# A change to a kernel

A Trainium2 kernel in raw Bass. Each change is traced through the code before it is run; then its result is given, and at the end why.

## The inputs

From the reference program:

~~~python
D_MODEL = 1024
BATCH = 1
SEQ = 256
DEPTH = 2
GRID_W = 64
CTX_LEN = 256
N_HEADS = 8
N_KV_HEADS = 2
HEAD_DIM = 64
GROUP = N_HEADS // N_KV_HEADS
ATTN_W = N_HEADS * HEAD_DIM
KV_W = N_KV_HEADS * HEAD_DIM
CONV_W = D_MODEL // 2
CONV_K = 3
WINDOW = 128
BLOCK = 128
D_FF = 2816
ROPE_THETA = 10000.0
EPS = 1e-6
N_MOD = 9
NEG_INF = -1e30
PROJ_SIZES = (ATTN_W, KV_W, KV_W, CONV_W, CONV_W, CONV_W, D_MODEL, D_MODEL)
PROJ_W = ATTN_W + 2 * KV_W + 3 * CONV_W + 2 * D_MODEL
kernel_name = 'hybrid_dit_gqa_sink_shortconv_macaron'
_drawn_inputs = setup_inputs
def setup_inputs(seed: int = 0) -> dict:
    key = jax.random.key(seed)
    ks = jax.random.split(key, 20)
    def nrm(k, shape, scale):
        return jax.random.normal(k, shape, jnp.float32) * scale
    return {
        'x': nrm(ks[0], (BATCH, SEQ, D_MODEL), 1.0),
        'c': nrm(ks[1], (BATCH, D_MODEL), 1.0),
        'ctx': nrm(ks[2], (BATCH, CTX_LEN, D_MODEL), 1.0),
        'c_ctx': nrm(ks[3], (D_MODEL,), 1.0),
        'w_ada': nrm(ks[4], (DEPTH, D_MODEL, N_MOD * D_MODEL), 0.5 * D_MODEL ** -0.5),
        'b_ada': nrm(ks[5], (DEPTH, N_MOD * D_MODEL), 0.02),
        'norm_w': 1.0 + nrm(ks[6], (DEPTH, 3, D_MODEL), 0.02),
        'ffn1_wi': nrm(ks[7], (DEPTH, D_MODEL, 2 * D_FF), D_MODEL ** -0.5),
        'ffn1_wo': nrm(ks[8], (DEPTH, D_FF, D_MODEL), D_FF ** -0.5),
        'w_in': nrm(ks[9], (DEPTH, D_MODEL, PROJ_W), D_MODEL ** -0.5),
        'conv_w': nrm(ks[10], (DEPTH, CONV_K, CONV_W), CONV_K ** -0.5),
        'sink': nrm(ks[11], (DEPTH, N_HEADS), 0.5),
        'w_oa': nrm(ks[12], (DEPTH, ATTN_W, D_MODEL), ATTN_W ** -0.5),
        'w_ob': nrm(ks[13], (DEPTH, CONV_W, D_MODEL), CONV_W ** -0.5),
        'w_out': nrm(ks[14], (DEPTH, D_MODEL, D_MODEL), D_MODEL ** -0.5),
        'ffn2_wi': nrm(ks[15], (DEPTH, D_MODEL, 2 * D_FF), D_MODEL ** -0.5),
        'ffn2_wo': nrm(ks[16], (DEPTH, D_FF, D_MODEL), D_FF ** -0.5),
        'final_norm_w': 1.0 + nrm(ks[17], (D_MODEL,), 0.02),
    }
def setup_inputs(seed=0):
    import zlib
    import numpy as np
    out = dict(_drawn_inputs(seed))
    spreads = {}
    factors = {'ctx': 3.357, 'norm_w': 4.582, 'sink': 8.0, 'final_norm_w': 2.88}
    for name, (base, spread) in spreads.items():
        noise = np.random.default_rng([zlib.crc32(name.encode()), seed]).standard_normal(out[name].shape)
        drawn = base * np.exp(spread * noise) if base else spread * noise
        out[name] = __import__('jax').numpy.asarray(drawn.astype(out[name].dtype))
    for name, factor in factors.items():
        out[name] = (out[name] * factor).astype(out[name].dtype)
    return out
~~~

## The kernel

This version passes the check below. Parts that the changes do not touch are left out, as marked.

~~~python
from contextlib import ExitStack
import numpy as np
import concourse.bass as bass
from concourse import mybir
P = 128
F32 = mybir.dt.float32
F32R = mybir.dt.float32r
ALU = mybir.AluOpType
ACT = mybir.ActivationFunctionType
AX_X = mybir.AxisListType.X
D = 1024
DC = D // P
SEQ = 256
CTX = 256
TOK = SEQ + CTX
DEPTH = 2
NMOD = 9
HEADS, KV_HEADS, HD = 8, 2, 64
ATTN_W, KV_W, CONV_W = HEADS * HD, KV_HEADS * HD, D // 2
CC = CONV_W // P
CONV_K = 3
WINDOW = 128
GRID_W = 64
DFF = 2816
FC = DFF // P
GROUPS = FC // 2
EPS = 1e-6
SCALE = HD ** -0.5
NEG = -1e30
Q0 = 0
K0 = ATTN_W
B0 = ATTN_W + 2 * KV_W
C0 = B0 + CONV_W
U0 = C0 + CONV_W
GA0 = U0 + CONV_W
GB0 = GA0 + D
RING = 4
PIECE = 8 * P
V_NORM, V_CONV, V_FIN, V_C = 0, 48, 72, 80
V_BADA = 96
NVEC = V_BADA + DEPTH * NMOD * DC
def shape_constants():
    d = np.arange(P) % HD
    t = np.arange(SEQ)
    pos = np.where((d < HD // 2)[:, None], (t // GRID_W)[None, :], (t % GRID_W)[None, :]).astype(np.float32)
    inv = (np.float32(10000.0) ** (-(d % (HD // 4)).astype(np.float32) / np.float32(HD // 4))).astype(np.float32)
    ang = (pos * inv[:, None]).astype(np.float32)
    rot = np.zeros((P, P))
    for i in range(P):
        if i % (HD // 2) < HD // 4:
            rot[i + HD // 4, i] = -1.0
        else:
            rot[i - HD // 4, i] = 1.0
    q, k = np.arange(P)[:, None], np.arange(P)[None, :]
    return np.concatenate([np.cos(ang), np.sin(ang), rot, np.eye(P), np.full((P, P), 1.0 / D),
                           np.where(k <= q, 0.0, NEG), np.where(k >= q, 0.0, NEG)], axis=1).astype(np.float32)
N_CONST = 2 * SEQ + 5 * P
WI_P, WO_P, OA_P, OB_P, OUT_P = 4 * GROUPS, FC, CC, CC, DC
UNITS = ["kv", "q0", "q1", "c0", "u0", "b0", "c1", "u1", "b1"] + [f"g{i}" for i in range(8)]
PROJ_P = 2 * len(UNITS)
ACT_UNITS = [u for u, k in enumerate(UNITS) if k[0] in "qkcg"]
DVE_UNITS = [u for u, k in enumerate(UNITS) if k[0] in "ub"]
def piece_plan():
    first, n, ways = {}, 0, []
    for l in range(DEPTH):
        for name, count in (("wi1", WI_P), ("wo1", WO_P), ("proj", PROJ_P), ("oa", OA_P), ("ob", OB_P),
                            ("out", OUT_P), ("wi2", WI_P), ("wo2", WO_P)):
            first[name, l] = n
            ways += [4 if name == "proj" and 2 <= j < 6 else 2 if name == "oa" else 1 for j in range(count)]
            n += count
    at, loaded = [0] * RING, []
    for j, w in enumerate(ways):
        at[j % RING] += 16 * w
        loaded.append(at[j % RING])
    return first, loaded, n
FIRST, LOADED, PIECES = piece_plan()
ADA_IN_FFN = {0: (2, 7, 1), 1: (9, 9, 0)}
HEAD0 = 8
STEP_HEAD = [b + 4 * r for b in range(4) for r in range(2)]
def bank_of(m):
    return (m + 4) % 8
def build(nc, x, c, ctx, c_ctx, w_ada, b_ada, norm_w, ffn1_wi, ffn1_wo, w_in, conv_w, sink, w_oa, w_ob, w_out,
          ffn2_wi, ffn2_wo, final_norm_w, consts, out):
    stack = ExitStack()
    with stack:
        def sb(name, shape, dt=F32):
            return stack.enter_context(nc.sbuf_tensor(name, shape, dt))
        def sem(name):
            return stack.enter_context(nc.semaphore(name))
        X = sb("X", [P, DC, TOK])
        hH = sb("hH", [P, DC, TOK], F32R)
        hL = sb("hL", [P, DC, TOK], F32R)
        raw = sb("raw", [P, RING, PIECE])
        wH = sb("wH", [P, RING, PIECE], F32R)
        wL = sb("wL", [P, RING, PIECE], F32R)
        T = sb("T", [P, 4, TOK])
        cst = sb("cst", [P, N_CONST])
        VT = sb("VT", [P, NVEC])
        mod = sb("mod", [P, DEPTH * NMOD, DC, 2])
        normA = sb("normA", [P, 3 * DEPTH, DC, 2])
        gateH = sb("gateH", [P, 3 * DEPTH, DC, 2])
        cact = sb("cact", [P, 2, DC])
        sinkP = sb("sinkP", [P, DEPTH * HEADS])
        sinkN = sb("sinkN", [P, DEPTH * HEADS])
        epsT = sb("epsT", [P, 1])
        root = sb("root", [P, 2, 8])
        stat = sb("stat", [P, 6, 4])
        with ExitStack() as r:
            adaA = r.enter_context(nc.sbuf_tensor("adaA", [P, 2, D], F32))
            with ExitStack() as s:
                GH = s.enter_context(nc.sbuf_tensor("GH", [P, FC, TOK], F32R))
                GL = s.enter_context(nc.sbuf_tensor("GL", [P, FC, TOK], F32R))
            with ExitStack() as s:
                s.enter_context(nc.sbuf_tensor("hidden_front", [P, FC - 4, TOK], F32))
                rowS = s.enter_context(nc.sbuf_tensor("rowS", [P, TOK], F32))
                s.enter_context(nc.sbuf_tensor("hidden_mid", [P, 3 + FC - 4, TOK], F32))
                adaB = s.enter_context(nc.sbuf_tensor("adaB", [P, 2, D], F32))
            with ExitStack() as s:
                s.enter_context(nc.sbuf_tensor("before_squares", [P, 36, TOK], F32))
                sqT = s.enter_context(nc.sbuf_tensor("sqT", [P, 4, TOK], F32))
            with ExitStack() as s:
                def mb(name, shape, dt=F32):
                    return s.enter_context(nc.sbuf_tensor(name, shape, dt))
                QH = mb("QH", [P, 4, TOK], F32R)
                QL = mb("QL", [P, 4, TOK], F32R)
                KH = mb("KH", [P, TOK], F32R)
                KL = mb("KL", [P, TOK], F32R)
                V32 = mb("V32", [P, TOK])
                VH = mb("VH", [P, 4, P], F32R)
                VL = mb("VL", [P, 4, P], F32R)
                YH = mb("YH", [P, CC, TOK], F32R)
                YL = mb("YL", [P, CC, TOK], F32R)
                GA = mb("GA", [P, DC, TOK])
                PTH = mb("PTH", [P, 3, TOK], F32R)
                PTL = mb("PTL", [P, 3, TOK], F32R)
                with ExitStack() as s2:
                    GB = s2.enter_context(nc.sbuf_tensor("GB", [P, DC, TOK], F32))
                cC = mb("cC", [P, 2, TOK])
                cU = mb("cU", [P, 2, 2, SEQ + 2])
                cY = mb("cY", [P, 2, TOK])
                ropeT = mb("ropeT", [P, 2, SEQ])
            with ExitStack() as s:
                xin = s.enter_context(nc.sbuf_tensor("xin", [P, 4, D], F32))
                vin = s.enter_context(nc.sbuf_tensor("vin", [P, 3, P], F32))
                ada0a = s.enter_context(nc.sbuf_tensor("ada0a", [P, 4, D], F32))
                s.enter_context(nc.sbuf_tensor("around_rows", [P, 9, P], F32))
                ada0b = s.enter_context(nc.sbuf_tensor("ada0b", [P, 8, D], F32))
            with ExitStack() as s:
                yout = s.enter_context(nc.sbuf_tensor("yout", [P, 2, D], F32))
        ps = [stack.enter_context(nc.psum_tensor(f"ps{i}", [P, TOK], F32)) for i in range(8)]
        cosT, sinT = cst[:, 0:SEQ], cst[:, SEQ:2 * SEQ]
        o = 2 * SEQ
        ada0 = [ada0a[:, k] for k in range(4)] + [ada0b[:, k] for k in range(8)] + [xin[:, k] for k in range(4)]
        ada = [adaA[:, 0], adaA[:, 1], adaB[:, 0], adaB[:, 1]]
        rotM, ident, meanM, mask0, mask1 = (cst[:, o + j * P:o + (j + 1) * P] for j in range(5))
        loaded = [sem(f"loaded{i}") for i in range(RING)]
        hi_done = sem("hi_done")
        lo_done = sem("lo_done")
        w_used = sem("w_used")
        in_vec, in_x, in_c, in_sink = sem("in_vec"), sem("in_x"), sem("in_c"), sem("in_sink")
        ada0_loaded = [sem(f"ada0_loaded{i}") for i in range(4)]
        ada_loaded = [sem(f"ada_loaded{i}") for i in range(4)]
        ada_used = sem("ada_used")
        bank5_zero = sem("bank5_zero")
        row_out = sem("row_out")
        ada_T = sem("ada_T")
        ada_part = sem("ada_part")
        ada_out = sem("ada_out")
        vec_T, vec_out, c_silu = sem("vec_T"), sem("vec_out"), sem("c_silu")
        x_T = sem("x_T")
        x_ready = sem("x_ready")
        sq_done = sem("sq_done")
        sq_four = sem("sq_four")
        sq_pair = sem("sq_pair")
        mean_mm = sem("mean_mm")
        rms = sem("rms")
        rms_diag = sem("rms_diag")
        rms_row = sem("rms_row")
        hp_done = sem("hp_done")
        h_hi, h_lo = sem("h_hi"), sem("h_lo")
        a_out, g_silu = sem("a_out"), sem("g_silu")
        g_prod, g_hi, g_lo = sem("g_prod"), sem("g_hi"), sem("g_lo")
        acc_mm = sem("acc_mm")
        oa_out, ob_out, ob_sum = sem("oa_out"), sem("ob_out"), sem("ob_sum")
        m_hi, m_lo = sem("m_hi"), sem("m_lo")
        proj_act, proj_dve = sem("proj_act"), sem("proj_dve")
        rope_mm, rope_done, q_hi, q_lo = sem("rope_mm"), sem("rope_done"), sem("q_hi"), sem("q_lo")
        v_T, v_hi, v_lo = sem("v_T"), sem("v_hi"), sem("v_lo")
        y_hi, y_lo = sem("y_hi"), sem("y_lo")
        s_mm, s_max, p_exp, p_norm = sem("s_mm"), sem("s_max"), sem("p_exp"), sem("p_norm")
        pt_mm, pt_hi, pt_lo = sem("pt_mm"), sem("pt_hi"), sem("pt_lo")
        pv_mm, o_hi, o_lo = sem("pv_mm"), sem("o_hi"), sem("o_lo")
        vec_step = sem("vec_step")
        fin_ready, fin_T, fin_out, stored = sem("fin_ready"), sem("fin_T"), sem("fin_out"), sem("stored")
        def wait(eng, s, v):
            if not isinstance(v, int) or v > 0:
                eng.wait_ge(s, v)
        T_AFTER = [TOK, TOK, TOK, TOK, TOK, SEQ, SEQ]
        T_NORM = [TOK, TOK, TOK, TOK, TOK, SEQ, SEQ]
        def halves(t):
            return t // SEQ
        def x_count(r, m):
            n = sum(DC * (1 if q == 0 else halves(T_AFTER[q])) for q in range(r))
            return n + (m + 1) * (1 if r == 0 else halves(T_AFTER[r]))
        def h_count(v, m):
            return sum(DC * halves(T_NORM[q]) for q in range(v)) + (m + 1) * halves(T_NORM[v])
        def tiles(l):
            return 3 if l == 0 else 2
        def tile_count(l, s, j):
            return (0 if l == 0 else 8 * 3) + s * tiles(l) + j + 1
        def wait_chunk(eng, l, name, m):
            idx = ("wo1", "oa", "ob", "out", "wo2").index(name)
            if m < DC - 1:
                eng.wait_ge(acc_mm, (DC - 1) * (5 * l + idx) + m + 1)
            else:
                pieces = {"wo1": WO_P, "oa": OA_P, "ob": OB_P, "out": OUT_P, "wo2": WO_P}[name]
                eng.wait_ge(w_used, FIRST[name, l] + pieces)
        squares = [T[:, m] for m in range(4)] + [sqT[:, m] for m in range(4)]
        SUM_TILES = (0, 4, 6)
        BUSY = (5, 6, 8)
        block = stack.enter_context(nc.Block())
        @block.sync
        def _(sp):
# ... lines 224 to 227 left out
            sp.dma_start(vin[88:96, 0, :], c_ctx.rearrange("(k p) -> k p", p=P)).then_inc(in_vec, 16)
            for l in range(DEPTH):
                sp.dma_start(vin[0:NMOD * DC, 1 + l, :],
                             b_ada[l].rearrange("(k p) -> k p", p=P)).then_inc(in_vec, 16)
# ... lines 232 to 235 left out
            def first_ada(h):
                for kk, dst in enumerate((ada0a[:], ada0b[:, 0:4]) if h == 0 else (ada0b[:, 4:8], xin[:])):
                    for j in range(2):
                        sp.dma_start(dst[:, :, j * TOK:(j + 1) * TOK],
                                     w_ada[0].rearrange("(k p) n -> p k n", p=P)[:, 4 * kk:4 * kk + 4,
                                                                                 j * D + h * TOK:j * D + (h + 1) * TOK]
                                     ).then_inc(ada0_loaded[2 * h + kk], 16)
            first_ada(0)
            def slot_free(n0, j, i=0):
                if isinstance(i, int):
                    wait(sp, lo_done, n0 + j + 4 * i - RING + 1)
                else:
                    sp.wait_ge(lo_done, i * 4 + (n0 + j - RING + 1))
            def load_columns(n0, j, src, kh, col, i=0):
                slot_free(n0, j, i)
                s = (n0 + j) % RING
                sp.dma_start(raw[:, s, :].rearrange("p (k n) -> p k n", k=4),
                             src.rearrange("(k p) n -> p k n", p=P)[:, 4 * kh:4 * kh + 4, bass.ds(col, 2 * P)]
                             ).then_inc(loaded[s], 16)
            def load_rows(n0, j, src, k, i=0):
                slot_free(n0, j, i)
                s = (n0 + j) % RING
                sp.dma_start(raw[:, s, :], src[bass.ds(k * P, P), :]).then_inc(loaded[s], 16)
            def ffn_loads(l, name, wi, wo):
                n0 = FIRST["wi" + name, l]
                def group(i, half):
                    for j in range(2 * half, 2 * half + 2):
                        load_columns(n0, j, wi, half, i * (2 * P) + (j % 2) * DFF, i)
# ... lines 264 to 271 left out
                n0 = FIRST["wo" + name, l]
                with sp.Fori(0, FC // RING) as i:
                    for j in range(RING):
                        load_rows(n0, j, wo, i * RING + j, i)
                for j in range(FC // RING * RING, FC):
                    load_rows(n0, j, wo, j)
            for l in range(DEPTH):
                ffn_loads(l, "1", ffn1_wi[l], ffn1_wo[l])
                n0 = FIRST["proj", l]
# ... lines 281 to 315 left out
        def _(pool):
            def load_ada(mi, k, base, i=None):
                l, j = mi
                need = 4 * base + k // 2 - 1
                if i is None:
                    wait(pool, ada_used, need)
                    src = w_ada[l, k * P:(k + 1) * P, j * D:(j + 1) * D]
                else:
                    pool.wait_ge(ada_used, i * 4 + need)
                    src = w_ada[l, k * P:(k + 1) * P, bass.ds(i * D + j * D, D)]
                pool.dma_start(ada[k % 4], src).then_inc(ada_loaded[k % 4], 16)
            def add_squares(v):
                t = T_NORM[v]
                for i, (m, k) in enumerate(((0, 1), (2, 3), (0, 2))):
                    if i < 2:
                        pool.wait_ge(sq_done, DC * v + k + 1)
                    else:
                        pool.wait_ge(sq_four, 3 * v + 2)
                    nc.gpsimd.tensor_tensor(squares[m][:, 0:t], squares[m][:, 0:t], squares[k][:, 0:t], ALU.add
                                            ).then_inc(sq_four, 1)
# ... lines 336 to 352 left out
        def _(pe):
            mm = nc.tensor.matmul
            def triple(dst, wa, wb, ra, rb, start, stop, group_check=True):
                kw = {} if group_check else {"skip_group_check": True}
                mm(dst, wa, ra, start=start, stop=False, **kw)
                mm(dst, wa, rb, start=False, stop=False, **kw)
                return mm(dst, wb, ra, start=False, stop=stop, **kw)
# ... lines 360 to 379 left out
            def ada_turn(base, i=None):
                pe.wait_ge(row_out, base + 1 if i is None else i + (base + 1))
                if i is None:
                    wait(pe, ada_out, base)
                else:
                    pe.wait_ge(ada_out, i + base)
                for q in range(4):
                    last = nc.tensor.transpose(ps[6][:, q * P:(q + 1) * P], rowS[:, q * P:(q + 1) * P], ident)
                last.then_inc(ada_T, 1)
# ... lines 389 to 412 left out
            def rows_piece(n0, j, k, ra, rb, t, start, stop, i=0, bank_wait=None):
                s = (n0 + j) % RING
                pe.wait_ge(lo_done, i * 4 + (n0 + j + 1))
                for m in range(DC):
                    if bank_wait is not None:
                        bank_wait(m)
                    last = triple(ps[bank_of(m)][:, 0:t], wH[:, s, m * P:(m + 1) * P], wL[:, s, m * P:(m + 1) * P],
                                  ra[:, bass.ds(k, 1), 0:t].rearrange("p a t -> p (a t)") if not isinstance(k, int) else ra[:, k, 0:t],
                                  rb[:, bass.ds(k, 1), 0:t].rearrange("p a t -> p (a t)") if not isinstance(k, int) else rb[:, k, 0:t],
# ... lines 422 to 425 left out
            def last_rows(n0, k, ra, rb, t):
                pe.wait_ge(lo_done, n0 + k + 2)
                for m in range(DC):
                    for kk in (k, k + 1):
                        s = (n0 + kk) % RING
                        ws = slice(m * P, (m + 1) * P)
                        last = triple(ps[bank_of(m)][:, 0:t], wH[:, s, ws], wL[:, s, ws], ra[:, kk, 0:t], rb[:, kk, 0:t],
                                      False, kk == k + 1, False)
                    if m < DC - 1:
                        last.then_inc(acc_mm, 1)
                last.then_inc(w_used, 2)
            def keep_busy(n):
                for _ in range(n):
                    mm(ps[7][:, 0:P], ident, cst[:, 0:P], start=True, stop=True, skip_group_check=True)
# ... lines 440 to 455 left out
            def spread_roots(v):
                t = T_NORM[v]
                for hf in range(halves(t)):
                    cs = slice(hf * SEQ, (hf + 1) * SEQ)
                    pe.wait_ge(rms_diag, sum(T_NORM[:v]) // P + 2 * (hf + 1))
                    mm(ps[4][:, cs], meanM, T[:, 2, cs], start=True, stop=True, skip_group_check=True
                       ).then_inc(rms_row, 1)
                if v < 6:
                    keep_busy(BUSY[2])
            def norm_pe(v):
                mean_squares(v)
                spread_roots(v)
            def ffn(f, v):
# ... lines 469 to 513 left out
                def bank_wait(m):
                    if m == 4:
                        pe.wait_ge(a_out, 2 * GROUPS * (f + 1))
                    if m == 6:
                        pe.wait_ge(g_silu, 2 * GROUPS * (f + 1))
                pe.wait_ge(g_lo, 2 * GROUPS * (f + 1) - 2)
                for j in range(RING):
                    rows_piece(n0, j, j, GH, GL, t, j == 0, False, bank_wait=bank_wait if j == 0 else None)
                with pe.Fori(1, FC // RING) as i:
                    for j in range(RING):
                        rows_piece(n0, j, i * RING + j, GH, GL, t, False, False, i)
                pe.wait_ge(g_lo, 2 * GROUPS * (f + 1))
                last_rows(n0, FC - 2, GH, GL, t)
            def rope(l, bi):
                o = (bi + 1) % 5
                pe.wait_ge(proj_act, 26 * l + (1 if bi == 4 else 3 + bi))
                if o >= 2:
                    pe.wait_ge(rope_done, 5 * l + o - 1)
                mm(ps[4 + o % 2][:, 0:SEQ], rotM, T[:, min(bi, 3), 0:SEQ], start=True, stop=True).then_inc(rope_mm, 1)
            def unit_banks_free(l, u):
                if u >= 2:
                    p = u - 2
                    if p in ACT_UNITS:
                        pe.wait_ge(proj_act, 26 * l + 2 * ACT_UNITS.index(p) + 2)
                    else:
                        pe.wait_ge(proj_dve, 8 * l + 2 * DVE_UNITS.index(p) + 2)
# ... lines 540 to 555 left out
            def transpose_probs(l, s):
                for j in range(tiles(l)):
                    pe.wait_ge(p_norm, tile_count(l, s, j))
                    for q in range(4):
                        src = T[:, j, q * P:(q + 1) * P] if j < 2 else \
                            T[:, 2, (q % 2) * CTX + (q // 2) * P:(q % 2) * CTX + (q // 2 + 1) * P]
                        last = nc.tensor.transpose(ps[4 + j][:, q * P:(q + 1) * P], src, ident)
                    last.then_inc(pt_mm, 1)
            def weigh_values(l, s):
# ... lines 565 to 567 left out
                for kb in range(4):
                    ks = slice(kb * P, (kb + 1) * P)
                    last = triple(ps[7][:, 0:SEQ].rearrange("p (t q) -> p t q", t=2), VH[:, kb, :], VL[:, kb, :],
                                  PTH[:, 0:2, ks], PTL[:, 0:2, ks], kb == 0, kb == 3)
                if l == 0:
                    for kb in range(2):
                        ks = slice(kb * CTX, (kb + 1) * CTX)
                        last = triple(ps[7][:, SEQ:TOK], VH[:, 2 + kb, :], VL[:, 2 + kb, :],
                                      PTH[:, 2, ks], PTL[:, 2, ks], kb == 0, kb == 1)
                last.then_inc(pv_mm, 1)
            def mixers(l):
# ... lines 579 to 604 left out
                def oa_bank(m):
                    if m == 0:
                        pe.wait_ge(o_lo, 8 * (l + 1))
                        pe.wait_ge(proj_act, 26 * (l + 1))
                for k in range(4):
                    rows_piece(FIRST["oa", l] + k, 0, k, QH, QL, t, k == 0, k == 3, bank_wait=oa_bank if k == 0 else None)
                def ob_bank(m):
                    pe.wait_ge(oa_out, 8 * l + m + 1)
# ... lines 613 to 615 left out
                def out_bank(m):
                    pe.wait_ge(ob_out, 8 * l + m + 1)
# ... lines 618 to 625 left out
            nc.tensor.transpose(ps[6][:, 0:96], vin[0:96, 0, :], ident[0:96, 0:96])
            for l in range(DEPTH):
                last = nc.tensor.transpose(ps[6][:, 96 + 72 * l:96 + 72 * (l + 1)], vin[0:72, 1 + l, :],
                                           ident[0:72, 0:72])
# ... lines 630 to 644 left out
            ada_turn(0)
            for l in range(DEPTH):
                ffn(2 * l, 3 * l)
                norm_pe(3 * l + 1)
# ... lines 649 to 658 left out
        def _(act):
            av = nc.scalar.activation
            def hi(n0, j=0, i=0):
                s = (n0 + j) % RING
                if n0 + j >= PIECES and isinstance(i, int):
                    return
                if isinstance(i, int):
                    act.wait_ge(loaded[s], LOADED[n0 + j + 4 * i])
                    wait(act, w_used, n0 + j + 4 * i - RING + 1)
                else:
                    act.wait_ge(loaded[s], i * 16 + LOADED[n0 + j])
                    act.wait_ge(w_used, i * 4 + (n0 + j - RING + 1))
                av(wH[:, s, :], raw[:, s, :], ACT.Copy).then_inc(hi_done, 1)
            def roots_act(v):
                t = T_NORM[v]
                for m in range(DC):
                    act.wait_ge(x_ready, x_count(v, m))
                    av(squares[m][:, 0:t], X[:, m, 0:t], ACT.Square).then_inc(sq_done, 1)
                act.wait_ge(mean_mm, v + 1)
                nb = 2 * t // P
                av(root[:, 0, 0:nb], ps[4][:, 0:nb], ACT.Sqrt, bias=epsT[:, 0:1]).then_inc(rms, 1)
            def shift_act(v, n0):
                t = T_NORM[v]
                shift = 9 * (v // 3) + 3 * (v % 3)
                for m in range(DC):
                    for hf in range(halves(t)):
                        c0 = h_count(v, m) - halves(t) + hf + 1
                        cs = slice(hf * SEQ, (hf + 1) * SEQ)
                        act.wait_ge(hp_done, c0)
                        av(hH[:, m, cs], T[:, m % 2, cs], ACT.Identity, bias=mod[:, shift, m, hf:hf + 1]).then_inc(h_hi, 1)
                    if m == 3:
                        hi(n0 + 2)
                    if m == 6:
                        hi(n0 + 3)
            def silu_evac(f, t, i):
# ... lines 694 to 698 left out
                for b in range(2):
                    act.wait_ge(g_prod, i * 2 + (2 * GROUPS * f + b + 1))
                    if static:
                        dst = GH[:, 2 * i + b, 0:t]
                    else:
                        dst = GH[:, bass.ds(i * 2 + b, 1), 0:t].rearrange("p a t -> p (a t)")
                    av(dst, T[:, 2 + b, 0:t], ACT.Copy).then_inc(g_hi, 1)
            def ffn_act(f, v):
# ... lines 707 to 710 left out
                def value_evac(i):
                    for b in range(2):
                        act.wait_ge(w_used, i * RING + (n0w + 3))
                        av(T[:, b, 0:t], ps[b][:, 0:t], ACT.Copy).then_inc(a_out, 1)
                def group(i):
                    hi(n0, 2, i)
                    hi(n0, 3, i)
                    silu_evac(f, t, i - 1)
                    hi(n0, 4, i)
                    hi(n0, 5, i)
                    value_evac(i)
# ... lines 722 to 735 left out
                n0 = FIRST["wo" + name, l]
                with act.Fori(0, FC // RING) as i:
                    for j in range(RING):
                        hi(n0, 2 + j, i)
                for j in range(FC // RING * RING, FC):
                    hi(n0 + 2 + j)
            def mixers_act(l):
# ... lines 743 to 745 left out
                def probs(s):
                    h = HEADS * l + STEP_HEAD[s]
                    for j in range(tiles(l)):
                        act.wait_ge(s_max, tile_count(l, s, j))
                        for q in range(2 if j == 2 else 1):
                            cs = slice(0, TOK) if j < 2 else slice(q * CTX, (q + 1) * CTX)
                            av(T[:, j, cs], ps[4 + j][:, cs], ACT.Exp, bias=stat[:, 1, j + q:j + q + 1], scale=SCALE,
                               accum_out=stat[:, 2, j + q:j + q + 1]).then_inc(p_exp, 1)
                    nq = 4 if l == 0 else 2
                    av(stat[:, 3, 0:nq], stat[:, 1, 0:nq], ACT.Exp, bias=sinkP[:, h:h + 1]).then_inc(p_exp, 1)
                def turned_probs(s):
                    for j in range(tiles(l)):
                        act.wait_ge(pt_mm, tile_count(l, s, j))
                        av(PTH[:, j, :], ps[4 + j][:], ACT.Copy).then_inc(pt_hi, 1)
                def head_out(s):
                    act.wait_ge(pv_mm, 8 * l + s + 1)
                    rows = slice((s % 2) * HD, (s % 2 + 1) * HD)
                    av(QH[rows, s // 2, 0:t], ps[7][rows, 0:t], ACT.Copy).then_inc(o_hi, 1)
                def unit_evac(u):
# ... lines 765 to 781 left out
                    else:
# ... lines 783 to 785 left out
                        G = GA if i < 4 else GB
# ... lines 787 to 789 left out
                def conv_high(pair):
                    for b in range(2):
                        act.wait_ge(proj_dve, 8 * l + 2 * DVE_UNITS.index(5 + 3 * pair) + b + 1)
                        av(YH[:, 2 * pair + b, 0:t], cY[:, b, 0:t], ACT.Copy).then_inc(y_hi, 1)
                for h in range(PROJ_P + 1):
                    if 2 <= h < PROJ_P:
                        hi(n0 + h + 2)
                    s, stage = divmod(h - HEAD0, 3)
                    if stage == 0 and 1 <= s <= HEADS:
                        head_out(s - 1)
                    if stage == 0 and 0 <= s < HEADS:
                        probs(s)
                    if stage == 2 and 0 <= s < HEADS:
                        turned_probs(s)
                    if h == 3:
                        act.wait_ge(rope_done, 5 * l + 1)
                        av(KH[:], T[:, 3, :], ACT.Copy).then_inc(q_hi, 1)
                        act.wait_ge(v_T, l + 1)
                        av(VH[:].rearrange("p b d -> p (b d)"), ps[6][:], ACT.Copy).then_inc(v_hi, 1)
                    if h in (5, 7):
                        for bi in (h - 5, h - 4):
                            act.wait_ge(rope_done, 5 * l + bi + 2)
                            av(QH[:, bi, 0:t], T[:, bi, 0:t], ACT.Copy).then_inc(q_hi, 1)
                    if h in (13, 19):
                        conv_high((h - 13) // 6)
                    if h % 2 == 0 and h >= 2 and h // 2 - 1 in ACT_UNITS:
                        unit_evac(h // 2 - 1)
                for n in range(FIRST["oa", l] + 2, FIRST["out", l] + 2):
                    hi(n)
                for m in range(DC):
                    act.wait_ge(ob_sum, 8 * l + m + 1)
                    av(hH[:, m, 0:t], GB[:, m, 0:t], ACT.Copy).then_inc(m_hi, 1)
                    if m in (0, 3):
                        hi(FIRST["out", l] + 2 + m // 3)
                for n in range(FIRST["out", l] + 4, FIRST["out", l] + DC + 2):
                    hi(n)
            act.wait_ge(vec_out, 1)
            act.wait_ge(vec_step, 1)
            av(cact[:].rearrange("p v k -> p (v k)"), VT[:, V_C:V_C + 16], ACT.Silu).then_inc(c_silu, 1)
            roots_act(0)
            hi(0)
            hi(1)
            for l in range(DEPTH):
                shift_act(3 * l, FIRST["wi1", l])
                ffn_act(2 * l, 3 * l)
                roots_act(3 * l + 1)
                shift_act(3 * l + 1, FIRST["proj", l])
                mixers_act(l)
                roots_act(3 * l + 2)
                shift_act(3 * l + 2, FIRST["wi2", l])
                ffn_act(2 * l + 1, 3 * l + 2)
                roots_act(3 * l + 3)
        @block.vector
        def _(dve):
            tt, ts, stt = nc.vector.tensor_tensor, nc.vector.tensor_scalar, nc.vector.scalar_tensor_tensor
            steps = [0]
            def mark(ins):
                steps[0] += 1
                ins.then_inc(vec_step, 1)
            def settle():
                dve.wait_ge(vec_step, steps[0])
            def lo(n0, j=0, i=0):
                s = (n0 + j) % RING
                if n0 + j >= PIECES and isinstance(i, int):
                    return
                dve.wait_ge(hi_done, i * 4 + (n0 + j + 1))
                tt(wL[:, s, :], raw[:, s, :], wH[:, s, :].bitcast(F32), ALU.subtract).then_inc(lo_done, 1)
            def rows_evac(base, i=None):
                dve.wait_ge(ada_used, 4 * (base + 1) if i is None else i * 4 + 4 * (base + 1))
                if i is not None or base > 0:
                    dve.wait_ge(ada_T, base if i is None else i + base)
                nc.vector.tensor_copy(rowS[:], ps[5][:]).then_inc(row_out, 1)
            def ada_evac(base, i=None):
                dve.wait_ge(ada_T, base + 1 if i is None else i + (base + 1))
                if i is None:
                    dst = mod[:, 0:2, 4 * base:4 * base + 4]
                    bias = VT[:, V_BADA:V_BADA + 2 * DC].rearrange("p (j k) -> p j k", j=2)[:, :, 4 * base:4 * base + 4]
                else:
                    dst = mod[:, bass.ds(i + base, 1)].rearrange("p a (h q) v -> p (a h) q v", h=2)
                    bias = VT[:, bass.ds(i * DC + (V_BADA + base * DC), DC)].rearrange("p (h q) -> p h q", h=2)
                part = ps[6][:].rearrange("p (q e h r) -> p h q e r", q=4, e=2, h=2)
                bias = bias.unsqueeze(3).broadcast_to([P, 2, 4, 2])
                tt(dst, part[:, :, :, 0, 0:2], bias, ALU.add).then_inc(ada_part, 1)
                dve.wait_ge(ada_part, base + 1 if i is None else i + (base + 1))
                tt(dst, part[:, :, :, 1, 0:2], dst, ALU.add).then_inc(ada_out, 1)
            def roots_dve(v):
                t = T_NORM[v]
                if v == 0:
                    add_pair(v, 4)
                add_pair(v, 6)
                dve.wait_ge(rms, v + 1)
                nb = 2 * t // P
                mark(nc.vector.reciprocal(root[:, 1, 0:nb], root[:, 0, 0:nb]))
                settle()
                for tb in range(t // P):
                    ts(T[:, 2, tb * P:(tb + 1) * P], ident, root[:, 1, 2 * tb:2 * tb + 1], float(D),
                       ALU.mult, ALU.mult).then_inc(rms_diag, 1)
            def scale_vector(v, need=None, ks=slice(0, DC)):
                mi = 9 * (v // 3) + 3 * (v % 3)
                dve.wait_ge(ada_out, mi + 2 if need is None else need)
                nk = ks.stop - ks.start
                mark(stt(normA[:, v, ks], mod[:, mi + 1, ks], 1.0,
                         VT[:, V_NORM + v * DC + ks.start:V_NORM + v * DC + ks.stop].unsqueeze(2
                                                                                 ).broadcast_to([P, nk, 2]),
                         ALU.add, ALU.mult))
                settle()
            def final_scale():
                t = T_NORM[6]
                dve.wait_ge(rms_row, sum(T_NORM) // SEQ)
                for m in range(DC):
                    if m >= 2:
                        dve.wait_ge(fin_T, 2 * (m - 1))
                    stt(T[:, m % 2, 0:t], X[:, m, 0:t], VT[:, V_FIN + m:V_FIN + m + 1], ps[4][:, 0:t],
                        ALU.mult, ALU.mult).then_inc(fin_ready, 1)
            def scale_dve(v, n0):
                t = T_NORM[v]
                mi = 9 * (v // 3) + 3 * (v % 3)
                dve.wait_ge(rms_row, sum(T_NORM[:v + 1]) // SEQ)
                def scaled(m):
                    for hf in range(halves(t)):
                        cs = slice(hf * SEQ, (hf + 1) * SEQ)
                        stt(T[:, m % 2, cs], X[:, m, cs], normA[:, v, m, hf:hf + 1], ps[4][:, cs],
                            ALU.mult, ALU.mult).then_inc(hp_done, 1)
                def low(m):
                    for hf in range(halves(t)):
                        cs = slice(hf * SEQ, (hf + 1) * SEQ)
                        dve.wait_ge(h_hi, h_count(v, m) - halves(t) + hf + 1)
                        stt(hL[:, m, cs], T[:, m % 2, cs], mod[:, mi, m, hf:hf + 1], hH[:, m, cs].bitcast(F32),
                            ALU.add, ALU.subtract).then_inc(h_lo, 1)
                scaled(0)
                for m in range(DC):
                    if v == 0 and m == 1:
                        lo(1)
                    if v == 0 and m == 3:
                        low(m)
                        rows_evac(1)
                        ada_evac(1)
                        scale_vector(0, 2, slice(4, DC))
                    if m + 1 < DC:
                        if m >= 1:
                            dve.wait_ge(h_lo, h_count(v, m - 1))
                        scaled(m + 1)
                    if v > 0 or m != 3:
                        low(m)
                    if m == 3:
                        lo(n0 + 2)
                    if m == 6:
                        lo(n0 + 3)
            def add_pair(v, m):
                t = T_NORM[v]
                dve.wait_ge(sq_done, DC * v + m + 2)
                tt(squares[m][:, 0:t], squares[m][:, 0:t], squares[m + 1][:, 0:t], ALU.add).then_inc(sq_pair, 1)
            def residual(r):
                t = T_AFTER[r]
                l, q = (r - 1) // 3, (r - 1) % 3
                mi = 9 * l + 3 * q + 2
                dve.wait_ge(ada_out, mi + 1)
                mark(ts(gateH[:, r - 1], mod[:, mi], 0.5, None, ALU.mult))
                settle()
                for m in range(DC):
                    wait_chunk(dve, l, ("wo1", "out", "wo2")[q], m)
                    for hf in range(halves(t)):
                        cs = slice(hf * SEQ, (hf + 1) * SEQ)
                        stt(X[:, m, cs], ps[bank_of(m)][:, cs], gateH[:, r - 1, m, hf:hf + 1], X[:, m, cs],
                            ALU.mult, ALU.add).then_inc(x_ready, 1)
                    if m == 6:
                        add_pair(r, 4)
            def product(f, t, i):
                for b in range(2):
                    dve.wait_ge(g_silu, i * 2 + (2 * GROUPS * f + b + 1))
                    dve.wait_ge(a_out, i * 2 + (2 * GROUPS * f + b + 1))
                    tt(T[:, 2 + b, 0:t], T[:, 2 + b, 0:t], T[:, b, 0:t], ALU.mult).then_inc(g_prod, 1)
                for b in range(2):
                    dve.wait_ge(g_hi, i * 2 + (2 * GROUPS * f + b + 1))
                    if isinstance(i, int):
                        high, low = GH[:, 2 * i + b, 0:t], GL[:, 2 * i + b, 0:t]
                    else:
                        high = GH[:, bass.ds(i * 2 + b, 1), 0:t].rearrange("p a t -> p (a t)")
                        low = GL[:, bass.ds(i * 2 + b, 1), 0:t].rearrange("p a t -> p (a t)")
                    tt(low, T[:, 2 + b, 0:t], high.bitcast(F32), ALU.subtract).then_inc(g_lo, 1)
            def ffn_dve(f, v):
                l, name = f // 2, "12"[f % 2]
                t = T_NORM[v]
                n0 = FIRST["wi" + name, l]
                def group(i, ada0=None):
                    if ada0 is not None:
                        rows_evac(ada0 - 1, i)
                    lo(n0, 2, i)
                    lo(n0, 3, i)
                    product(f, t, i - 1)
                    if ada0 is not None:
                        ada_evac(ada0 - 1, i)
                    lo(n0, 4, i)
                    lo(n0, 5, i)
                lo(n0, 4)
                lo(n0, 5)
                ada0, count, g0 = ADA_IN_FFN.get(f, (None, 0, 0))
                if g0:
                    group(1)
                if count:
                    with dve.Fori(g0 + 1, g0 + count + 1) as i:
                        group(i, ada0 - g0)
                if g0 + count + 1 < GROUPS - 1:
                    with dve.Fori(g0 + count + 1, GROUPS - 1) as i:
                        group(i)
                i = GROUPS - 1
                lo(n0 + 4 * i + 2)
                lo(n0 + 4 * i + 3)
                product(f, t, i - 1)
                lo(n0 + 4 * i + 4)
                lo(n0 + 4 * i + 5)
                product(f, t, i)
                n0 = FIRST["wo" + name, l]
                with dve.Fori(0, FC // RING) as i:
                    for j in range(RING):
                        lo(n0, 2 + j, i)
                for j in range(FC // RING * RING, FC):
                    lo(n0 + 2 + j)
            def rope_dve(l, bis):
                t = TOK if l == 0 else SEQ
                for bi in bis:
                    o = (bi + 1) % 5
                    dve.wait_ge(rope_mm, 5 * l + o + 1)
                    w = T[:, min(bi, 3), 0:SEQ]
                    mark(tt(ropeT[:, bi % 2, :], ps[4 + o % 2][:, 0:SEQ], sinT, ALU.mult))
                    mark(tt(w, w, cosT, ALU.mult))
                    settle()
                    tt(w, w, ropeT[:, bi % 2, :], ALU.add).then_inc(rope_done, 1)
                for bi in bis:
                    dve.wait_ge(q_hi, 5 * l + (bi + 1) % 5 + 1)
                    if bi < 4:
                        tt(QL[:, bi, 0:t], T[:, bi, 0:t], QH[:, bi, 0:t].bitcast(F32), ALU.subtract).then_inc(q_lo, 1)
                    else:
                        tt(KL[:], T[:, 3, :], KH[:].bitcast(F32), ALU.subtract).then_inc(q_lo, 1)
            def conv_taps(l, pair):
                segs = 2 if l == 0 else 1
                for k in range(CONV_K):
                    for b in range(2):
                        tap = VT[:, V_CONV + (l * CONV_K + k) * CC + 2 * pair + b:][:, 0:1]
                        src = cU[:, b, 0:segs, k:k + SEQ]
                        dst = cY[:, b, 0:segs * SEQ].rearrange("p (s t) -> p s t", s=segs)
                        if k == 0:
                            mark(ts(dst, src, tap, None, ALU.mult))
                        else:
                            mark(stt(dst, src, tap, dst, ALU.mult, ALU.add))
                    settle()
            def y_low(l, pair, t):
                for b in range(2):
                    dve.wait_ge(y_hi, 4 * l + 2 * pair + b + 1)
                    tt(YL[:, 2 * pair + b, 0:t], cY[:, b, 0:t], YH[:, 2 * pair + b, 0:t].bitcast(F32),
                       ALU.subtract).then_inc(y_lo, 1)
            def mixers_dve(l):
                t = TOK if l == 0 else SEQ
                segs = t // SEQ
                n0 = FIRST["proj", l]
                mark(nc.vector.memset(cU[:].rearrange("p a b c -> p (a b c)"), 0.0))
                settle()
                def unit_evac(u):
                    kind = UNITS[u]
                    dve.wait_ge(w_used, n0 + 2 * u + 2)
                    banks = [ps[2 * (u % 2) + b] for b in range(2)]
                    if kind[0] == "u":
                        dve.wait_ge(proj_act, 26 * l + 2 * ACT_UNITS.index(u - 1) + 2)
                        for b in range(2):
                            tt(cU[:, b, 0:segs, 1:SEQ + 1], banks[b][:, 0:t].rearrange("p (s t) -> p s t", s=segs),
                               cC[:, b, 0:t].rearrange("p (s t) -> p s t", s=segs), ALU.mult).then_inc(proj_dve, 1)
                        dve.wait_ge(proj_dve, 8 * l + 2 * DVE_UNITS.index(u) + 2)
                        conv_taps(l, int(kind[1]))
                    else:
                        for b in range(2):
                            w = cY[:, b, 0:t]
                            tt(w, banks[b][:, 0:t], w, ALU.mult).then_inc(proj_dve, 1)
                def maxima(s):
                    h = HEADS * l + STEP_HEAD[s]
                    for j, (edge, cs) in enumerate(((mask0, slice(P, 2 * P)), (mask1, slice(0, P)))):
                        dve.wait_ge(s_mm, tile_count(l, s, j))
                        mark(tt(ps[4 + j][:, cs], ps[4 + j][:, cs], edge, ALU.add))
                    for j in range(tiles(l)):
                        if j == 2:
                            dve.wait_ge(s_mm, tile_count(l, s, 2))
                            nq, src = 2, ps[6][:].rearrange("p (q k) -> p q k", q=2)
                        else:
                            if j == 0:
                                settle()
                            nq, src = 1, ps[4 + j][:]
                        mark(nc.vector.tensor_reduce(stat[:, 0, j:j + nq], src, AX_X, ALU.max))
                        settle()
                        ts(stat[:, 1, j:j + nq], stat[:, 0, j:j + nq], -SCALE, sinkN[:, h:h + 1], ALU.mult, ALU.min
                           ).then_inc(s_max, 1)
                def normalise(s):
                    nq = 4 if l == 0 else 2
                    dve.wait_ge(p_exp, (nq + 1) * (s + 1) + (40 if l else 0))
                    mark(tt(stat[:, 4, 0:nq], stat[:, 2, 0:nq], stat[:, 3, 0:nq], ALU.add))
                    settle()
                    mark(nc.vector.reciprocal(stat[:, 5, 0:nq], stat[:, 4, 0:nq]))
                    settle()
                    for j in range(tiles(l)):
                        for q in range(2 if j == 2 else 1):
                            cs = slice(0, TOK) if j < 2 else slice(q * CTX, (q + 1) * CTX)
                            ins = ts(T[:, j, cs], T[:, j, cs], stat[:, 5, j + q:j + q + 1], None, ALU.mult)
                            if j == 2 and q == 0:
                                mark(ins)
                                settle()
                            else:
                                ins.then_inc(p_norm, 1)
                def turned_probs(s):
                    for j in range(tiles(l)):
                        dve.wait_ge(pt_hi, tile_count(l, s, j))
                        tt(PTL[:, j, :], ps[4 + j][:], PTH[:, j, :].bitcast(F32), ALU.subtract).then_inc(pt_lo, 1)
                def head_out(s):
                    dve.wait_ge(o_hi, 8 * l + s + 1)
                    rows = slice((s % 2) * HD, (s % 2 + 1) * HD)
                    tt(QL[rows, s // 2, 0:t], ps[7][rows, 0:t], QH[rows, s // 2, 0:t].bitcast(F32),
                       ALU.subtract).then_inc(o_lo, 1)
# ... lines 1104 to 1128 left out
                for m in range(DC):
                    wait_chunk(dve, l, "oa", m)
                    stt(GA[:, m, 0:t], GA[:, m, 0:t], 1.0, ps[bank_of(m)][:, 0:t], ALU.add, ALU.mult
                        ).then_inc(oa_out, 1)
                for n in range(FIRST["ob", l] + 2, FIRST["ob", l] + 6):
                    lo(n)
                dve.wait_ge(oa_out, 8 * (l + 1))
                def branch_gate(m):
                    wait_chunk(dve, l, "ob", m)
                    stt(GB[:, m, 0:t], GB[:, m, 0:t], 1.0, ps[bank_of(m)][:, 0:t], ALU.add, ALU.mult
                        ).then_inc(ob_out, 1)
                def branch_sum(m):
                    dve.wait_ge(ob_out, 8 * l + m + 1)
                    tt(GB[:, m, 0:t], GB[:, m, 0:t], GA[:, m, 0:t], ALU.add).then_inc(ob_sum, 1)
                def branch_low(m):
                    dve.wait_ge(m_hi, 8 * l + m + 1)
                    tt(hL[:, m, 0:t], GB[:, m, 0:t], hH[:, m, 0:t].bitcast(F32), ALU.subtract).then_inc(m_lo, 1)
# ... lines 1146 to 1164 left out
            nc.vector.tensor_copy(VT[:], ps[6][:, 0:NVEC]).then_inc(vec_out, 1)
            mark(nc.vector.memset(epsT[:], EPS))
            for m in range(DC):
                dve.wait_ge(x_T, m + 1)
                nc.vector.tensor_copy(X[:, m, :], ps[m % 4][:]).then_inc(x_ready, 1)
            roots_dve(0)
            dve.wait_ge(in_sink, 16)
            mark(ts(sinkN[:], sinkP[:], -1.0, None, ALU.mult))
            dve.wait_ge(vec_out, 1)
            lo(0)
            rows_evac(0)
            ada_evac(0)
            scale_vector(0, 1, slice(0, 4))
            for l in range(DEPTH):
                if l > 0:
                    scale_vector(3 * l)
# ... lines 1181 to 1203 left out
_INS = ["x", "c", "ctx", "c_ctx", "w_ada", "b_ada", "norm_w", "ffn1_wi", "ffn1_wo", "w_in", "conv_w", "sink", "w_oa",
        "w_ob", "w_out", "ffn2_wi", "ffn2_wo", "final_norm_w"]
def kernel(**inputs):
# ... lines 1207 to 1210 left out
    for name in _INS + ["shape_consts"]:
        a = shape_constants() if name == "shape_consts" else np.ascontiguousarray(inputs[name])
        arrays[f"in_{name}"] = a
        args.append(nc.dram_tensor(f"in_{name}", a.shape, mybir.dt.from_np(a.dtype), kind="ExternalInput").ap())
    args.append(nc.dram_tensor("out", (1, SEQ, D), F32, kind="ExternalOutput").ap())
# ... lines 1216 to 1219 left out
~~~

## The check

Each version is built for the chip and then run in the instruction-level simulator with its race detector on. The run must end, and the outputs must be finite and agree with the reference within bounds. A version can fail by a data race, a semaphore race, a deadlock, NaN or inf, wrong values, a read of memory that it has not written, or a refusal by the build. The simulator fills memory that was never written with NaN and refuses most reads of bytes that still belong to an earlier tile. The race detector takes semaphore waits and drains, with what follows from them, as order. Queue order serves between TensorE's matmuls and transposes, except in the row-tile case below; on another engine it does not order a compute instruction's write after an earlier compute instruction's read, whatever the distance. It also counts as data races, when nothing orders them, two engines on one PSUM bank and 32-partition quadrant, reads included; two matmuls from different row tiles of one tiling mode into one bank and quadrant; and two Pool instructions in which different Q7 cores both read or both write the same 16 partitions, the cores being counted from each operand's start partition. A wait on an engine's compute instruction covers its earlier compute instructions. Most reads of SBUF or PSUM bytes last written under another tensor's name are refused, padding included.

## Change 1, to the kernel above

~~~diff
--- before.py
+++ after.py
@@ -55,6 +55,7 @@
     return np.concatenate([np.cos(ang), np.sin(ang), rot, np.eye(P), np.full((P, P), 1.0 / D),
                            np.where(k <= q, 0.0, NEG), np.where(k >= q, 0.0, NEG)], axis=1).astype(np.float32)
 N_CONST = 2 * SEQ + 5 * P
+G_ROW = TOK + 4
 WI_P, WO_P, OA_P, OB_P, OUT_P = 4 * GROUPS, FC, CC, CC, DC
 UNITS = ["kv", "q0", "q1", "c0", "u0", "b0", "c1", "u1", "b1"] + [f"g{i}" for i in range(8)]
 PROJ_P = 2 * len(UNITS)
@@ -97,8 +98,8 @@
         cst = sb("cst", [P, N_CONST])
         VT = sb("VT", [P, NVEC])
         mod = sb("mod", [P, DEPTH * NMOD, DC, 2])
-        normA = sb("normA", [P, 3 * DEPTH, DC, 2])
-        gateH = sb("gateH", [P, 3 * DEPTH, DC, 2])
+        normA = sb("normA", [P, DC, 2])
+        gateH = sb("gateH", [P, DC, 2])
         cact = sb("cact", [P, 2, DC])
         sinkP = sb("sinkP", [P, DEPTH * HEADS])
         sinkN = sb("sinkN", [P, DEPTH * HEADS])
@@ -108,8 +109,8 @@
         with ExitStack() as r:
             adaA = r.enter_context(nc.sbuf_tensor("adaA", [P, 2, D], F32))
             with ExitStack() as s:
-                GH = s.enter_context(nc.sbuf_tensor("GH", [P, FC, TOK], F32R))
-                GL = s.enter_context(nc.sbuf_tensor("GL", [P, FC, TOK], F32R))
+                GH = s.enter_context(nc.sbuf_tensor("GH", [P, FC, G_ROW], F32R))
+                GL = s.enter_context(nc.sbuf_tensor("GL", [P, FC, G_ROW], F32R))
             with ExitStack() as s:
                 s.enter_context(nc.sbuf_tensor("hidden_front", [P, FC - 4, TOK], F32))
                 rowS = s.enter_context(nc.sbuf_tensor("rowS", [P, TOK], F32))
@@ -888,7 +889,7 @@
                 mi = 9 * (v // 3) + 3 * (v % 3)
                 dve.wait_ge(ada_out, mi + 2 if need is None else need)
                 nk = ks.stop - ks.start
-                mark(stt(normA[:, v, ks], mod[:, mi + 1, ks], 1.0,
+                mark(stt(normA[:, ks], mod[:, mi + 1, ks], 1.0,
                          VT[:, V_NORM + v * DC + ks.start:V_NORM + v * DC + ks.stop].unsqueeze(2
                                                                                  ).broadcast_to([P, nk, 2]),
                          ALU.add, ALU.mult))
@@ -908,7 +909,7 @@
                 def scaled(m):
                     for hf in range(halves(t)):
                         cs = slice(hf * SEQ, (hf + 1) * SEQ)
-                        stt(T[:, m % 2, cs], X[:, m, cs], normA[:, v, m, hf:hf + 1], ps[4][:, cs],
+                        stt(T[:, m % 2, cs], X[:, m, cs], normA[:, m, hf:hf + 1], ps[4][:, cs],
                             ALU.mult, ALU.mult).then_inc(hp_done, 1)
                 def low(m):
                     for hf in range(halves(t)):
@@ -944,13 +945,13 @@
                 l, q = (r - 1) // 3, (r - 1) % 3
                 mi = 9 * l + 3 * q + 2
                 dve.wait_ge(ada_out, mi + 1)
-                mark(ts(gateH[:, r - 1], mod[:, mi], 0.5, None, ALU.mult))
+                mark(ts(gateH[:], mod[:, mi], 0.5, None, ALU.mult))
                 settle()
                 for m in range(DC):
                     wait_chunk(dve, l, ("wo1", "out", "wo2")[q], m)
                     for hf in range(halves(t)):
                         cs = slice(hf * SEQ, (hf + 1) * SEQ)
-                        stt(X[:, m, cs], ps[bank_of(m)][:, cs], gateH[:, r - 1, m, hf:hf + 1], X[:, m, cs],
+                        stt(X[:, m, cs], ps[bank_of(m)][:, cs], gateH[:, m, hf:hf + 1], X[:, m, cs],
                             ALU.mult, ALU.add).then_inc(x_ready, 1)
                     if m == 6:
                         add_pair(r, 4)
~~~

### Trace

1. The hunks in order.
   - `G_ROW = TOK + 4` is 516.
   - `normA` and `gateH` lose their per-norm dimension: 384 bytes each become 64.
   - `GH` and `GL` become `[P, FC, G_ROW]`, so every chunk after GH[0] moves relative to adaA. Their aliases (`rowS`, `adaB`, `sqT`, the mixer buffers) are still laid out as before, mostly in units of 512 words.
   - `scale_vector` writes `normA[:, ks]` and `scaled` reads `normA[:, m, ...]`.
   - `residual` writes and reads `gateH` without `r - 1`.
   - No semaphore or PSUM bank changes.

2. Does it fit? Bytes per partition:
   - X, hH, hL take 49152 and raw, wH, wL take 49152. T is 8192, cst 4608, VT 960, mod 1152.
   - normA and gateH are 128, cact 64, the two sinks 128, epsT 4, root 64, stat 96. adaA is 8192.
   - The sum is 121892. GH and GL are 2*22*516*4 = 90816, giving 212708. The old total was 212644.
   - The Trainium skill gives about 208 KiB usable. Padding epsT to 32 bytes gives 212736, so about 100 bytes remain. The mixer scope ends at word 22016, below the 22704 of GH and GL. It fits.

3. `normA` is now shared. Can the write for v pass reads for v-1?
   - The last reader is `scaled(7)`, which increments `hp_done`. ACT waits `hp_done` and increments `h_hi`, and `low(7)` on DVE waits `h_hi` before its last op.
   - A later `scale_vector` therefore stands behind those reads. For v = 0 the two calls write 0:4 and 4:8, and the second precedes `scaled(4)`.
   - Some call sites are in the omitted part of the DVE block (1181 to 1203). The printed order is sound.

4. `gateH` is shared. The last reads in `residual(r)` increment `x_ready`. ACT's Square waits for it and increments `sq_done`, and `add_pair(v, 6)` waits `sq_done` at DC*v + 8 on DVE. The next gateH write comes after that. Closed.

5. Are the operands legal? A row of 2064 bytes is 4-byte aligned. `bass.ds(..., 1)` with `0:t` merges a dimension of size 1. In ffn 3, t = 256 under a 512-word row already has that form, so the stride is harmless. The four pad words are never read, because every printed access stops at t.

6. Word map after adaA:
   - GH[c] is at 516c. GL[c] is at 11352 + 516c.
   - rowS follows `hidden_front` of 18*512, so it is 9216..9728.
   - adaB starts at (18+1+21)*512 = 20480 and ends at 22528.
   - sqT is 18432..20480.
   - Formerly rowS was exactly GH[18] and adaB exactly GL[18..21].
   - Now GH[17] is 8772..9284 and covers rowS words 9216..9284. GL[17] is 20124..20636 and covers adaB words 20480..20636. GL[13] (18060..18572) reaches into sqT.

7. sqT against GL[13..17]. ACT writes squares 4 to 7 after `x_ready`, which follows `acc_mm` or `w_used` from `last_rows`. That stage reads only chunks 20 and 21, at 21672 and above. Chunks 13 to 17 were read by earlier matmuls, and the Trainium skill says matmuls complete in program order. Closed.

8. ffn 0, `ADA_IN_FFN[0] = (2, 7, 1)`. The turns run with i = 2..8.
   - At i = 8, `product(7)` and its copies write chunks 14 and 15. GH[15] ends at 8252 and GL[15] at 19604. Both are clear of rowS and adaB.
   - Group 9 writes chunk 17 without a turn. `ada_evac` at i = 8 waited `ada_T` on DVE before group 9's `g_prod`, which ACT waits for. Ordered.
   - Pool's wait before refilling adaB for mod 9 is left out. It already had to cover chunks 18 to 21, which are read later than 17.

9. ffn 1, `(9, 9, 0)`. It turns mods 9 to 17 with i = 1..9, and t = T_NORM[2] = 512. At i = 1 the copies write chunks 0 and 1; at i = 5, chunks 8 and 9, with GH[9] ending at 5156. Clear. At i = 9 `silu_evac(8)` writes chunks 16 and 17. This is the trip to follow.

10. GL[17] at i = 9. DVE first runs `rows_evac(8, 9)`, which waits `ada_used` at 36 + 36 = 72. All of mod 17's rows in adaB are then consumed. `product(8)` writes GL[17] later on the same DVE queue, behind that wait. Closed.

11. GH[17] at i = 9. DVE's order in `group` is:
    - `rows_evac`, which writes rowS and brings `row_out` to 18
    - `lo(2)`, `lo(3)`
    - `product(8)`, which increments `g_prod`
    - `ada_evac`, which waits `ada_T` at 18

    ACT waits `g_prod` at 18 + 22 + b + 1 - 2 with i-1 = 8, so for b = 1 at 16 + 22 + 2 = 40. It then writes `GH[:, 17, 0:512]`. PE in `ada_turn` waits `row_out` at 18 and transposes rowS. For q = 0 it reads words 9216..9344, of which 9216..9284 are also GH[17].

12. Does anything put PE's read before ACT's write?
    - The wait on `ada_T` stands after `product` on DVE, so `g_prod` carries nothing from this turn.
    - `product(8)` waits `g_silu` and `a_out` of group 8. `value_evac(8)` waits `w_used` for group 8's piece.
    - `hi(n0, 3, 9)` waits `w_used` at n0 + 36, the end of group 8. `lo` waits only `hi_done`.
    - These reach PE up to group 8's pieces, whereas the turn needs the rowS written in DVE's group 9.
    - PE's `ffn` body and the first lines of `silu_evac` are left out. An order could come from the turn sitting before group 8's last pieces, or from a wait there on `ada_T`. No printed line supplies either.

13. Why the old layout was safe: GH[18] is written in group 10, after `ada_evac` at i = 9 has waited `ada_T`. The shift brings the overlap one group earlier, before that wait. If ACT's copy lands first, the transpose would also read bytes last written as GH and spoil mod 17. Both are schedule-dependent consequences of the same missing order.

14. Weighing. Space, shared normA and gateH, sqT and adaB all close. The forecast is a data race in layer 0's second feed-forward: ACT writing the tail of GH[17] against PE reading the start of rowS. It ranks above a foreign-bytes read or wrong values, since those need a particular timing. The remaining doubt is the omitted PE placement of the turn.

Verdict before the run: it fails with a data race (chance of passing: 7 in 100).

### Result

The version failed with a data race.

~~~text
RaceCondition: Single-core race (core 0)
WRITE(GH) without proper synchronization with prior op READ(rowS) which is PE instruction #4497, but this WRITE is only synchronized with PE instructions through #4472.
Prior Instruction I-4180 :  PE Matmult wait:S[ada_out]>=17 out=[dt.float32@ps6_set:[[512, 128], [1, 128]]] in=[dt.float32@cst_set+640:[[1152, 128], [1, 128]], dt.float32@rowS_set:[[512, 128], [1, 128]]] start_tensor_calc=True stop_tensor_calc=True is_transpose=True tile_size=(128, 128) tile_position=(0, 0) 
Current Instruction I-8313 : ACT Activation out=[dt.float32r@GH_set:R[Activation_tmp_8311][[11352, 128], [1, 512]]] in=[dt.float32@T_set+1536:[[2048, 128], [1, 512]], 0, 1, 0] func=ActivationFunctionType.Copy  update:S[g_hi]++1
~~~

## Trying a fix

Steps 11 to 13 found it. The named `rowS` transpose waits `ada_out` >= 17, the turn at i = 9; ACT's 512-word GH copy is synchronized through PE #4472, short of #4497. The 516-word row moved GH[17] over words 9216..9284, so the aliases must move too.

~~~diff
--- before.py
+++ after.py
@@ -113,7 +113,7 @@
                 GL = s.enter_context(nc.sbuf_tensor("GL", [P, FC, G_ROW], F32R))
             with ExitStack() as s:
-                s.enter_context(nc.sbuf_tensor("hidden_front", [P, FC - 4, TOK], F32))
+                s.enter_context(nc.sbuf_tensor("hidden_front", [P, FC - 4, G_ROW], F32))
                 rowS = s.enter_context(nc.sbuf_tensor("rowS", [P, TOK], F32))
-                s.enter_context(nc.sbuf_tensor("hidden_mid", [P, 3 + FC - 4, TOK], F32))
+                s.enter_context(nc.sbuf_tensor("hidden_mid", [P, FC * G_ROW - TOK], F32))
                 adaB = s.enter_context(nc.sbuf_tensor("adaB", [P, 2, D], F32))
             with ExitStack() as s:
@@ -145,5 +145,5 @@
                 vin = s.enter_context(nc.sbuf_tensor("vin", [P, 3, P], F32))
                 ada0a = s.enter_context(nc.sbuf_tensor("ada0a", [P, 4, D], F32))
-                s.enter_context(nc.sbuf_tensor("around_rows", [P, 9, P], F32))
+                s.enter_context(nc.sbuf_tensor("around_rows", [P, 9 * P + (FC - 4) * (G_ROW - TOK)], F32))
                 ada0b = s.enter_context(nc.sbuf_tensor("ada0b", [P, 8, D], F32))
             with ExitStack() as s:
~~~

`rowS` becomes 9288..9800, inside GH[18]; `adaB` becomes 20640..22688, inside GL[18..21], under the 22704 end, so the space total stays. Group 10 writes GH[18] after `ada_evac` waited `ada_T`. `ada0b` would have met `rowS` at 9728; the larger `around_rows` starts it at 9800 and ends it at 17992, below `sqT`. The remaining risk is a left-out wait on the moved `adaB` or `ada0b`, but their neighbours are nearly unchanged. Chance of passing: 90 in 100.

The patched version passed the check.

The run confirms the realigned layout: no race was reported and the outputs stayed within bounds (the patched version was not run on a chip). It cures the fault and adds no wait; `G_ROW` and the shared `normA` and `gateH` stay. Moving the aliases need not be the only cure: a wait on `ada_T` before the copy, which step 12 names, was not tried. The need of the `around_rows` hunk is not proven: `rows_evac(0)` waits `ada_used` at 4, which likely covers PE's reads of `ada0b`'s first row.

## Why change 1 failed

The rule comes from the message and the check: a write must be ordered after another engine's earlier read of the same bytes, by semaphore waits or drains and what follows from them. Before the change, rowS was exactly GH[18], written one group later, behind DVE's wait on `ada_T`. The Trainium skill's overview calls unsynchronised access by independent engines a real hazard. On a chip, the transpose could therefore take overwritten modulation rows, depending on timing (not run).

The trace in hindsight. Steps 11 and 12 decided it, and hold: DVE increments the `g_prod` that ACT waits for before it waits on `ada_T` itself, and nothing printed links PE's transpose to the copy. Step 12 left PE's turn placement open; the message settles that the needed order is absent. Steps 3, 4, 8 and 12 rested partly on left-out lines, and step 2's epsT padding is a guess; the failing version did build. Step 13's read of GH bytes and spoiled mod 17 were not seen in a run; the patched version restores the order and so lacks them.

To carry over. When a buffer's row pitch changes, recompute where each overlaid tensor falls in chunks, and check for each newly overlapped chunk that the old wait or another orders its writes after the overlaid tensor's last use, and that tensor's writes after the chunk's last use.
